# A change to a kernel

A Trainium2 kernel in Tile for eight cores. Each change is traced through the code before it is run; then its result is given, and at the end why.

## The inputs

From the reference program:

~~~python
D_MODEL = 1024
BATCH = 1
SEQ = 2048
DEPTH = 2
DEC_BATCH = 1
DEC_SEQ = 256
PAST_LEN = 128
N_MIXERS = 2
N_ATTN_LAYERS = (DEPTH + 1) // 2
N_FNET_LAYERS = DEPTH // 2
DA_HEADS = 8
DA_HEAD_DIM = D_MODEL // DA_HEADS // 2
DA_V_DIM = 2 * DA_HEAD_DIM
FN_GROUPS = 8
FN_GROUP_DIM = D_MODEL // FN_GROUPS
Q_BLOCK = 128
EPS = 1e-6
SUBLN_EPS = 1e-5
LAMBDA_STD = 0.1
kernel_name = "diffattn_fnet_interleaved_encoder"
_drawn_inputs = setup_float32
def setup_float32(seed: int = 0) -> dict:
    key = jax.random.key(0)
    ks = jax.random.split(key, 16)
    D = D_MODEL
    na, nf = N_ATTN_LAYERS, N_FNET_LAYERS
    nrm = jax.random.normal
    return {
        "x_prompt": nrm(ks[0], (BATCH, SEQ, D), jnp.float32),
        "x_sample": nrm(ks[1], (DEC_BATCH, DEC_SEQ, D), jnp.float32),
        "attn_norm": 1.0 + 0.01 * nrm(ks[2], (na, D), jnp.float32),
        "attn_w_in": nrm(ks[3], (na, D, 4 * D), jnp.float32) * D ** -0.5,
        "attn_lambda_q1": LAMBDA_STD * nrm(ks[4], (na, DA_HEAD_DIM), jnp.float32),
        "attn_lambda_k1": LAMBDA_STD * nrm(ks[5], (na, DA_HEAD_DIM), jnp.float32),
        "attn_lambda_q2": LAMBDA_STD * nrm(ks[6], (na, DA_HEAD_DIM), jnp.float32),
        "attn_lambda_k2": LAMBDA_STD * nrm(ks[7], (na, DA_HEAD_DIM), jnp.float32),
        "attn_subln": 1.0 + 0.01 * nrm(ks[8], (na, DA_V_DIM), jnp.float32),
        "attn_w_out": nrm(ks[9], (na, D, D), jnp.float32) * D ** -0.5,
        "fnet_norm": 1.0 + 0.01 * nrm(ks[10], (nf, D), jnp.float32),
        "fnet_w_in": nrm(ks[11], (nf, D, 2 * D), jnp.float32) * D ** -0.5,
        "fnet_w_out": nrm(ks[12], (nf, D, D), jnp.float32) * D ** -0.5,
        "final_norm": 1.0 + 0.01 * nrm(ks[13], (D,), jnp.float32),
    }
def setup_float32(seed=0):
    import zlib
    import numpy as np
    out = dict(_drawn_inputs(seed))
    spreads = {}
    factors = {'attn_norm': 5.878,
     'attn_lambda_k1': 3.78,
     'attn_lambda_q2': 3.988,
     'attn_subln': 8.0,
     'fnet_norm': 8.0,
     'final_norm': 5.483}
    for name, (base, spread) in spreads.items():
        noise = np.random.default_rng([zlib.crc32(name.encode()), seed]).standard_normal(out[name].shape)
        drawn = base * np.exp(spread * noise) if base else spread * noise
        out[name] = __import__('jax').numpy.asarray(drawn.astype(out[name].dtype))
    for name, factor in factors.items():
        out[name] = (out[name] * factor).astype(out[name].dtype)
    return out
def setup_inputs():
    return {k: jnp.asarray(v).astype(jnp.bfloat16) for k, v in setup_float32(0).items()}
~~~

## The kernel

This version passes the check below.

~~~python
import numpy as np
import concourse.bass as bass
from concourse import mybir
from concourse.libnrt import PhysicalAddress
from concourse.replica_groups import logical_to_physical_core_id, get_dma_mask_from_physical
F32, F16, BF = mybir.dt.float32, mybir.dt.float16, mybir.dt.bfloat16
ALU = mybir.AluOpType
AF = mybir.ActivationFunctionType
GROUPS = [list(range(8))]
S = 2048
SS = 256
T = S + SS
D = 1024
KT = 8
OWN = 288
def input_shard_spec():
    return {}
def _tables():
    k2 = np.arange(128)
    ang = 2 * np.pi * np.outer(k2, k2) / 128
    cs = np.concatenate([np.cos(ang), np.sin(ang)], 1) / 16.0
    csn = np.stack([cs, -cs], 1)
    s = np.arange(1024)
    m = np.arange(512)
    ae = 2 * np.pi * (np.outer(s, 2 * m) % 2048) / 2048
    ao = 2 * np.pi * (np.outer(s, 2 * m + 1) % 2048) / 2048
    df = np.stack([np.cos(ae), np.sin(ae), np.cos(ao), np.sin(ao)], 1) / 64.0
    df = df.reshape(8, 128, 4, 512).transpose(1, 0, 2, 3)
    ny = ((-1.0) ** np.arange(128) / 64.0).reshape(128, 1)
    s2 = np.arange(256)
    a2 = 2 * np.pi * (np.outer(s2, s2) % 256) / 256
    sc = 8.0 / np.sqrt(256.0 * 128.0)
    ds = np.stack([np.cos(a2), -np.sin(a2)], 1) * sc
    ds = ds.reshape(2, 128, 2, 256).transpose(1, 0, 2, 3)
    slopes = np.repeat((8.0 * 2.0 ** -(np.arange(8) + 1.0))[:, None], 128, 1)[:, :, None]
    f16 = lambda a: np.ascontiguousarray(a).astype(np.float16)
    return dict(csn=f16(csn), df=f16(df), ny=f16(ny), ds=f16(ds),
                slopes=np.ascontiguousarray(slopes).astype(np.float32),
                idh=np.eye(128, dtype=np.float16),
                m32=np.ascontiguousarray((np.arange(128)[:, None] % 32 == np.arange(128)[None, :] % 32) / 1024.0).astype(np.float32))
def kernel(tc, ins, outs):
    nc = tc.nc
    ENG = mybir.EngineType
    with tc.manual_schedule(engines={ENG.PE, ENG.DVE, ENG.Activation, ENG.SP, ENG.Pool}):
        _body(tc, ins, outs)
def _body(tc, ins, outs):
    nc = tc.nc
    from contextlib import ExitStack
    ENG = mybir.EngineType
    tb = {k: nc.inline_tensor(v, name="tab_" + k) for k, v in _tables().items()}
    PSUM = bass.MemoryType.PSUM
    xp, xs = ins["x_prompt"], ins["x_sample"]
    w_in = ins["attn_w_in"]
    pid_a = nc.scalar.partition_id()
    pid_g = nc.gpsimd.partition_id()
    def after(dma, inst, reason):
        tc.add_manual_dep(dma.ins, inst.ins.name, mybir.DependencyInfo(mybir.DependencyClass.Sync, mybir.DependencyReason.DATA), reason=reason)
    def opened(outs_, sems):
        x = tc.collective(replica_groups=GROUPS, shared_outs=outs_, sems=sems)
        return x, x.__enter__()
    def a2a(cc, k, dst, src):
        inc = cc.remote_dma_broadcast_einops(dst[:], src[:], remote_sem=cc.sems[k], rearrange="R P S F -> S P R F")
        cc.wait_inc(cc.sems[k], inc, acquire=[dst[:]])
    with ExitStack() as es, nc.allow_non_contiguous_dma(reason="small loads"):
        per = es.enter_context(tc.sbuf_pool(name="per", bufs=1))
        att = es.enter_context(tc.sbuf_pool(name="att", bufs=1))
        ones_bf = per.tile([128, 128], BF, name="ones_bf")
        nc.vector.memset(ones_bf[:], 1.0)
        ones_f = per.tile([128, 128], F32, name="ones_f")
        nc.vector.memset(ones_f[:], 1.0)
        nhalf = per.tile([128, 18], F32, name="nhalf")
        nc.vector.memset(nhalf[:], -0.5)
        epsx = per.tile([128, 1], F32, name="epsx")
        nc.vector.memset(epsx[:], 1e-6)
        idh = per.tile([128, 128], F16, name="idh")
        idb = per.tile([128, 128], BF, name="idb")
        qT = att.tile([128, T], F16, name="qT")
        kT = att.tile([128, T], F16, name="kT")
        V = att.tile([128, 18, 129], F16, name="V")
        zg = att.tile([128, 18, 128], F16, name="zg")
        bias = att.tile([128, 3968], F16, name="bias")
        xown = per.tile([128, KT, OWN], BF, name="xown")
        slope = per.tile([128, 1], F32, name="slope")
        neglam = per.tile([128, 1], F32, name="neglam")
        gsub = per.tile([128, 1], F32, name="gsub")
        gf = per.tile([128, KT], F32, name="gf")
        gab = per.tile([128, KT], BF, name="gab")
        gfb = per.tile([128, KT], BF, name="gfb")
        gsb = per.tile([128, 1], BF, name="gsb")
        lamv = per.tile([128, 4, 64], BF, name="lamv")
        rc = per.tile([128, 18], F32, name="rc")
        rch = per.tile([128, 18], F32, name="rch")
        rsS = per.tile([128, SS], F32, name="rsS")
        send1 = per.tile([128, 8, OWN], F16, name="send1")
        xw = es.enter_context(tc.sbuf_pool(name="xw", bufs=1))
        xT = xw.tile([128, KT, T], BF, name="xT")
        wg = xw.tile([128, KT, 4, 128], F16, name="wg")
        late = es.enter_context(tc.sbuf_pool(name="late", bufs=1, reuse_waits="tile"))
        wo = late.tile([128, KT, D], BF, name="wo")
        wo_src = ins["attn_w_out"][0].rearrange("(t p) c -> p t c", p=128)
        wi_src = ins["fnet_w_in"][0].rearrange("(t p) c -> p t c", p=128)
        with tc.tile_pool(name="aps", bufs=1, space=PSUM) as ap, tc.sbuf_pool(name="atw", bufs=1, reuse_waits="tile") as aw:
            big = lambda: ap.tile([128, 1024], F32, name="sp", bufs=3)
            bank = lambda shape=(128, 512), dt=F32: ap.tile(list(shape), dt, name="ob", bufs=2)
            rs = aw.tile([128, S], F32, name="rs")
            def load_w(eng, pid, j):
                wb = aw.tile([128, KT, 128], BF, name="wb%d" % j, tag="ost", bufs=2)
                eng.dma_start(out=wb[:], in_=w_in[0, :, bass.ds(pid * 128 + j * 1024, 128)].rearrange("(t p) c -> p t c", p=128))
                return wb
            wbs = {}
            nc.gpsimd.dma_start(out=slope[:], in_=tb["slopes"][bass.ds(pid_g, 1), :, :].rearrange("a p o -> (a p) o"))
            nc.scalar.dma_start(out=gab[:], in_=ins["attn_norm"][0].rearrange("(t p) -> p t", p=128))
            for j in (1, 0):
                wbs[j] = load_w(nc.scalar, pid_a, j)
            nc.scalar.preload_act_table_set("natural_log_exp_and_others")
            for o, n in ((0, 256), (256, 256), (512, 512), (1024, 512), (1536, 512)):
                nc.sync.dma_start(out=xT[:, :, o:o + n], in_=xp[0, o:o + n, :], transpose=True)
            pid_s = nc.sync.partition_id()
            nc.sync.dma_start(out=xT[:, :, 2048:2304], in_=xs[0], transpose=True)
            wbs[3] = load_w(nc.sync, pid_s, 3)
            for i, nm in enumerate(("attn_lambda_q1", "attn_lambda_k1", "attn_lambda_q2", "attn_lambda_k2")):
                nc.sync.dma_start(out=lamv[:, i, :], in_=ins[nm][0:1, :].to_broadcast([128, 64]))
            nc.sync.dma_start(out=gsb[:], in_=ins["attn_subln"].rearrange("o p -> p o"))
            nc.sync.dma_start(out=idh[:], in_=tb["idh"][:])
            nc.sync.dma_start(out=gfb[:], in_=ins["fnet_norm"][0].rearrange("(t p) -> p t", p=128))
            bm = aw.tile([128, 2, 128], F16, name="bm", tag="y", bufs=2)
            nc.gpsimd.iota(bm[:, 0], pattern=[[-1, 128]], base=0, channel_multiplier=1, allow_small_or_imprecise_dtypes=True)
            nc.gpsimd.iota(bm[:, 1], pattern=[[1, 128]], base=0, channel_multiplier=-1, allow_small_or_imprecise_dtypes=True)
            nc.gpsimd.iota(bias[:, 0:1920], pattern=[[-1, 1920]], base=1920, channel_multiplier=1, allow_small_or_imprecise_dtypes=True)
            nc.gpsimd.iota(bias[:, 2048:3968], pattern=[[1, 1920]], base=128, channel_multiplier=-1, allow_small_or_imprecise_dtypes=True)
            nc.vector.tensor_tensor(bias[:, 1920:2048], bm[:, 0], bm[:, 1], op=ALU.max)
            nc.gpsimd.memset(V[:, :, 128:129], 1.0)
            warm = aw.tile([128, 512], BF, name="warm", tag="sqj", bufs=2)
            nc.vector.memset(warm[:], 0.0)
            wp = bank()
            for i in range(9):
                nc.tensor.matmul(wp[:], ones_bf[:], warm[:], start=True, stop=True)
            kq0, k12 = big(), big()
            kp = [kq0[:, 0:512], k12[:, 0:512], k12[:, 512:1024], None]
            qp0 = kq0[:, 512:1024]
            sqs = {}
            sss = {}
            def proj(out, j, o, n, ts=range(KT)):
                for t in ts:
                    nc.tensor.matmul(out, wg[:, t, j, :], xT[:, t, o:o + n], start=t == 0, stop=t == KT - 1)
            def fold_w(eng, j):
                eng.tensor_mul(wg[:, :, j, :], wbs[j][:], gab[:].unsqueeze(2).to_broadcast([128, KT, 128]))
            def squares(ci, o, n, tags=("pt", "pt")):
                if n == 512:
                    lo, hi = [aw.tile([128, 4, 512], BF, name="sq%d" % i, tag=tags[i], bufs=7 if tags[i] == "pt" else 3) for i in range(2)]
                else:
                    sq = aw.tile([128, KT, n], BF, name="sqS", tag="p", bufs=3)
                    lo, hi = sq[:, 0:4, :], sq[:, 4:8, :]
                nc.vector.tensor_mul(lo[:, 0:4, :], xT[:, 0:4, o:o + n], xT[:, 0:4, o:o + n])
                nc.scalar.activation(hi[:, 0:3, :], xT[:, 4:7, o:o + n], AF.Square)
                nc.gpsimd.tensor_mul(hi[:, 3, :], xT[:, 7, o:o + n], xT[:, 7, o:o + n])
                sqs[ci] = (lo, hi)
            def rstd(ci, n, out):
                ss = bank()
                i = 0
                for part in sqs[ci]:
                    for t in range(4):
                        nc.tensor.matmul(ss[:, :n], ones_bf[:], part[:, t, :], start=i == 0, stop=i == 7)
                        i += 1
                def act():
                    nc.scalar.activation(out, ss[:, :n], AF.Ln, scale=1.0 / D, bias=epsx[:, 0:1])
                    nc.scalar.activation(out, out, AF.Exp, scale=-0.5)
                return act
            def columns(src, b0, nb):
                sc = bank((128, 16))
                for b in range(nb):
                    nc.tensor.matmul(sc[:, b:b + 1], src[0:1, 128 * b:128 * b + 128], ones_f[0:1, 0:1], start=True, stop=True)
                nc.vector.tensor_copy(rc[:, b0:b0 + nb], sc[:, :nb])
                nc.gpsimd.tensor_scalar(rch[:, b0:b0 + nb], rc[:, b0:b0 + nb], scalar1=0.5, scalar2=None, op0=ALU.mult)
            def k_out(ci, ps, n=512, r=None):
                o = 512 * ci
                nc.vector.tensor_mul(kT[:, o:o + n], ps, rs[:, o:o + n] if r is None else r)
            def q_out(ci, ps, n=512, r=None):
                o = 512 * ci
                nc.vector.scalar_tensor_tensor(qT[:, o:o + n], ps, -1.0, rs[:, o:o + n] if r is None else r, op0=ALU.mult, op1=ALU.mult)
            rsl = lambda ci: rs[:, 512 * ci:512 * ci + 512]
            fold_w(nc.vector, 1)
            fold_w(nc.gpsimd, 0)
            for h in (0, 256):
                proj(kq0[:, h:h + 256], 1, h, 256)
                proj(kq0[:, 512 + h:768 + h], 0, h, 256)
            squares(0, 0, 512)
            act = rstd(0, 512, rsl(0))
            squares(1, 512, 512)
            act()
            proj(kp[1], 1, 512, 512)
            act = rstd(1, 512, rsl(1))
            k_out(0, kp[0])
            q_out(0, qp0)
            nc.vector.tensor_scalar(bias[:], bias[:], scalar1=slope[:, 0:1], scalar2=None, op0=ALU.mult)
            act()
            squares(2, 1024, 512)
            proj(kp[2], 1, 1024, 512)
            k_out(1, kp[1])
            wbs[2] = load_w(nc.scalar, pid_a, 2)
            def scores(t, c):
                sps = [big(), big()]
                for h in (0, 512):
                    for m in range(2):
                        k0 = c * 1024 + h
                        nc.tensor.matmul(sps[m][:, h:h + 512], qT[64 * m:64 * m + 64, t * 128:t * 128 + 128],
                                         kT[64 * m:64 * m + 64, k0:k0 + 512], start=True, stop=True)
                return sps
            PT, OS, SB, MX, ost = {}, {}, {}, {}, {}
            groups = [[0, 1, 2, 3], [4, 5, 6, 7], [8, 9, 10], [16, 17], [11, 12, 13], [14], [15]]
            group_of = {t: g for g in groups for t in g}
            TAIL = (11, 14, 15)
            def ttr(t, c, m, sp):
                if t not in SB:
                    SB[t] = [aw.tile([128, 2048], F32, name="sb", bufs=4) for _ in range(2)]
                    MX[t] = aw.tile([128, 2, 2], F32, name="mx", bufs=4)
                mx = MX[t]
                bo = 1920 - 128 * t + c * 1024
                nc.vector.tensor_tensor_reduce(
                    out=SB[t][m][:, c * 1024:c * 1024 + 1024], in0=sp[:], in1=bias[:, bo:bo + 1024], scale=0.125,
                    scalar=3e38 if c == 0 else mx[:, m, 0:1], op0=ALU.add, op1=ALU.min, accum_out=mx[:, m, c:c + 1])
            def softmax(t, m, split=1):
                p = aw.tile([128, 2048], F16, name="p", bufs=3)
                pt = aw.tile([128, 16, 128], F16, name="pt", bufs=7)
                n = 2048 // split
                for i in range(split):
                    nc.scalar.activation(p[:, n * i:n * i + n], SB[t][m][:, n * i:n * i + n], AF.Exp, scale=-1.0, bias=MX[t][:, m, 1:2])
                    nc.sync.dma_start_transpose(out=pt[:, 16 // split * i:16 // split * (i + 1), :], in_=p[:, n * i:n * i + n])
                PT[t, m] = pt
            events = {}
            def later(n, f):
                events.setdefault(half[0] + n, []).append(f)
            half = [0]
            pend = []
            def evac(f):
                if False:
                    pend.append(f)
                else:
                    f()
            def vz_units(kind, blks):
                hold = {}
                nb, b0 = len(blks), blks[0]
                j = 2 if kind == "v" else 3
                def unit(i):
                    if i == 0:
                        hold["ps"] = bank((128, 2, 128))
                    b = blks[i]
                    for t in range(KT):
                        nc.tensor.matmul(hold["ps"][:, i, :], xT[:, t, b * 128:b * 128 + 128], wg[:, t, j, :], start=t == 0, stop=t == KT - 1)
                    if i == nb - 1:
                        evac(drain)
                def drain():
                    ps = hold["ps"]
                    if kind == "v":
                        for k in range(nb):
                            nc.scalar.activation(V[:, b0 + k, 0:128], ps[:, k], AF.Copy, scale=rc[:, b0 + k:b0 + k + 1])
                        return
                    raw = aw.tile([128, 2, 128], F32, name="raw", bufs=4)
                    nc.scalar.copy(raw[:, :nb], ps[:, :nb])
                    sc = rc[:, b0:b0 + nb].unsqueeze(2).to_broadcast([128, nb, 128])
                    th = aw.tile([128, 2, 128], F16, name="th", bufs=3)
                    for k in range(nb):
                        nc.scalar.activation(th[:, k], ps[:, k], AF.Tanh, scale=rch[:, b0 + k:b0 + k + 1])
                    def rest():
                        nc.gpsimd.tensor_mul(raw[:, :nb], raw[:, :nb], sc)
                        nc.gpsimd.tensor_mul(th[:, :nb], th[:, :nb], raw[:, :nb])
                        nc.gpsimd.tensor_add(zg[:, b0:b0 + nb], th[:, :nb], raw[:, :nb])
                    later(1, rest)
                return lambda: [unit(i) for i in range(nb)]
            def q_units(ci):
                def unit(h):
                    ps = bank((128, 256))
                    o = 512 * ci + 256 * h
                    proj(ps[:], 0, o, 256)
                    evac(lambda: nc.vector.scalar_tensor_tensor(qT[:, o:o + 256], ps[:], -1.0, rs[:, o:o + 256], op0=ALU.mult, op1=ALU.mult))
                return [lambda: unit(0), lambda: unit(1)]
            def sample_kq_units():
                def u2():
                    ps = bank((128, 256))
                    proj(ps[:], 1, 2048, 256)
                    evac(lambda: k_out(4, ps[:], 256, rsS[:]))
                def u3():
                    ps = bank((128, 256))
                    proj(ps[:], 0, 2048, 256)
                    evac(lambda: q_out(4, ps[:], 256, rsS[:]))
                return [u2, u3]
            def pv_units(t):
                def mk(m, k0):
                    def f():
                        if m == 0 and k0 == 0:
                            OS[t] = bank((128, 2, 129))
                        for kb in range(k0, k0 + 8):
                            nc.tensor.matmul(OS[t][:, m, :], PT[t, m][:, kb, :], V[:, kb, :], start=kb == 0, stop=kb == 15)
                        if m == 1 and k0 == 8:
                            pv_done(t)
                    return f
                return [mk(m, k0) for m in range(2) for k0 in (0, 8)]
            def pv_done(t):
                g = group_of[t]
                if t in (14, 15):
                    group_done(g, OS[t][:].unsqueeze(1))
                    return
                def drain():
                    if t == g[0]:
                        ost[g[0]] = aw.tile([128, 4, 2, 129], F32, name="ost", bufs=2)
                    nc.scalar.copy(ost[g[0]][:, t - g[0]], OS[t][:])
                    if t == g[-1]:
                        group_done(g, ost[g[0]])
                evac(drain)
            def group_done(g, O):
                n = len(g)
                hold = {}
                zb = zg[:, g[0]:g[0] + n]
                def c1():
                    r = aw.tile([128, 4, 2], F32, name="r", bufs=2)
                    nc.vector.reciprocal(r[:, :n], O[:, :n, :, 128])
                    nc.vector.tensor_scalar(r[:, :n, 1], r[:, :n, 1], scalar1=neglam[:, 0:1], scalar2=None, op0=ALU.mult)
                    dd = aw.tile([128, 4, 128], F32, name="dd", bufs=2)
                    if g[0] in TAIL:
                        for i in range(n):
                            nc.vector.tensor_scalar(dd[:, i], O[:, i, 0, 0:128], scalar1=r[:, i, 0:1], scalar2=None, op0=ALU.mult)
                        for i in range(n):
                            nc.vector.scalar_tensor_tensor(dd[:, i], O[:, i, 1, 0:128], r[:, i, 1:2], dd[:, i], op0=ALU.mult, op1=ALU.add)
                    else:
                        pr = aw.tile([128, 4, 2, 128], F32, name="pr", bufs=1)
                        nc.gpsimd.tensor_mul(pr[:, :n], O[:, :n, :, 0:128], r[:, :n].unsqueeze(3).to_broadcast([128, n, 2, 128]))
                        nc.gpsimd.tensor_add(dd[:, :n], pr[:, :n, 0], pr[:, :n, 1])
                        nc.gpsimd.tensor_mul(pr[:, :n, 0], dd[:, :n], dd[:, :n])
                        hold["pr"] = pr
                    hold["dd"] = dd
                def c2():
                    dd = hold["dd"]
                    st = aw.tile([128, 4], F32, name="st", bufs=2)
                    rr = aw.tile([128, 4], F32, name="rr", bufs=2)
                    y = aw.tile([128, 4, 128], F16, name="y", bufs=2)
                    hold["y"] = y
                    if g[0] in TAIL:
                        sqj = aw.tile([128, 128], F32, name="sqj", bufs=2)
                        for i in range(n):
                            nc.vector.tensor_tensor_reduce(out=sqj[:], in0=dd[:, i], in1=dd[:, i], scale=1.0 / 128, scalar=1e-5,
                                                           op0=ALU.mult, op1=ALU.add, accum_out=st[:, i:i + 1])
                    else:
                        nc.vector.tensor_reduce(st[:, :n], hold["pr"][:, :n, 0], axis=mybir.AxisListType.X, op=ALU.add)
                        nc.vector.tensor_scalar(st[:, :n], st[:, :n], scalar1=1.0 / 128, scalar2=1e-5, op0=ALU.mult, op1=ALU.add)
                    nc.gpsimd.tensor_tensor(rr[:, :n], st[:, :n], nhalf[:, :n], op=ALU.pow)
                    if g[0] in TAIL:
                        for i in range(n):
                            nc.vector.scalar_tensor_tensor(y[:, i], dd[:, i], rr[:, i:i + 1], zb[:, i], op0=ALU.mult, op1=ALU.mult)
                    else:
                        nc.gpsimd.tensor_mul(dd[:, :n], dd[:, :n], rr[:, :n].unsqueeze(2).to_broadcast([128, n, 128]))
                        nc.gpsimd.tensor_mul(y[:, :n], dd[:, :n], zb)
                def c3():
                    yp = bank((128, 4, 128), F16)
                    for i in range(n):
                        nc.tensor.transpose(yp[:, i], hold["y"][:, i], idh[:])
                    def drain():
                        if g[0] >= 16:
                            nc.scalar.activation(send1[:, :, 256:288], yp[:, 0:2].rearrange("p a (b c) -> p (a b) c", c=32), AF.Copy, scale=gsub[:, 0:1])
                        else:
                            half_, r0 = (0, g[0]) if g[0] < 8 else (128, g[0] - 8)
                            nc.scalar.activation(send1[:, r0:r0 + n, half_:half_ + 128], yp[:, :n], AF.Copy, scale=gsub[:, 0:1])
                    evac(drain)
                if g[0] in TAIL:
                    later(1, lambda: (c1(), c2()))
                    later(2, c3)
                else:
                    later(1, c1)
                    later(4, c2)
                    later(8, c3)
            def sample_scores():
                SB[16] = aw.tile([128, 2, 2, 256], F32, name="sbS", tag="sb", bufs=4)
                MX[16] = aw.tile([128, 2, 2], F32, name="mx", bufs=4)
                for t in (16, 17):
                    sp = big()
                    for m in range(2):
                        nc.tensor.matmul(sp[:, 512 * m:512 * m + 256], qT[64 * m:64 * m + 64, t * 128:t * 128 + 128],
                                         kT[64 * m:64 * m + 64, 2048:2304], start=True, stop=True)
                    for m in range(2):
                        bo = 1920 - 128 * (t - 16)
                        nc.vector.tensor_tensor_reduce(
                            out=SB[16][:, t - 16, m], in0=sp[:, 512 * m:512 * m + 256], in1=bias[:, bo:bo + 256], scale=0.125,
                            scalar=3e38, op0=ALU.add, op1=ALU.min, accum_out=MX[16][:, t - 16, m:m + 1])
            def sample_softmax():
                p = aw.tile([128, 2, 2, 256], F16, name="pS", tag="p", bufs=3)
                pt = aw.tile([128, 8, 128], F16, name="ptS", tag="pt", bufs=7)
                for t in range(2):
                    for m in range(2):
                        nc.scalar.activation(p[:, t, m], SB[16][:, t, m], AF.Exp, scale=-1.0, bias=MX[16][:, t, m:m + 1])
                nc.sync.dma_start_transpose(out=pt[:], in_=p[:].rearrange("p a b c -> p (a b c)"))
                PT[16] = pt
            def sample_pv_units():
                def mk(t):
                    def f():
                        OS[t] = bank((128, 2, 129))
                        for m in range(2):
                            for kb in range(2):
                                nc.tensor.matmul(OS[t][:, m, :], PT[16][:, 4 * (t - 16) + 2 * m + kb, :], V[:, 16 + kb, :], start=kb == 0, stop=kb == 1)
                        pv_done(t)
                    return f
                return [mk(16), mk(17)]
            vu = [vz_units("v", [b, b + 1]) for b in range(0, 18, 2)]
            zu = [vz_units("z", [b, b + 1]) for b in range(0, 18, 2)]
            others = vu[:8] + q_units(1) + zu[0:2] + q_units(2) + vu[8:] + sample_kq_units() + zu[2:4] + q_units(3) + zu[4:6] + zu[8:9] + zu[6:8]
            pvq = []
            def run(q, k):
                for _ in range(min(k, len(q))):
                    q.pop(0)()
            def lambdas():
                lj = aw.tile([128, 64], F32, name="lj", tag="sqj", bufs=2)
                ls = aw.tile([128, 2], F32, name="ls")
                for i in range(2):
                    nc.vector.tensor_tensor_reduce(out=lj[:], in0=lamv[:, 2 * i, :], in1=lamv[:, 2 * i + 1, :], scale=1.0, scalar=0.0,
                                                   op0=ALU.mult, op1=ALU.add, accum_out=ls[:, i:i + 1])
                nc.scalar.activation(ls[:], ls[:], AF.Exp)
                nc.vector.tensor_tensor(neglam[:], ls[:, 1:2], ls[:, 0:1], op=ALU.subtract)
                nc.vector.tensor_scalar(neglam[:], neglam[:], scalar1=-0.2, scalar2=None, op0=ALU.add)
            def pair(t, c):
                sps = scores(t, c)
                return lambda: [ttr(t, c, m, sps[m]) for m in range(2)]
            pair(0, 0)()
            squares(3, 1536, 512, ("pt", "p"))
            act = rstd(2, 512, rsl(2))
            act()
            kp[3] = bank()[:]
            proj(kp[3], 1, 1536, 512)
            k_out(2, kp[2])
            tt = pair(1, 0)
            act = rstd(3, 512, rsl(3))
            act()
            tt()
            columns(rs[:, 0:1536], 0, 12)
            fold_w(nc.vector, 2)
            k_out(3, kp[3])
            run(others, 1)
            columns(rs[:, 1536:2048], 12, 4)
            fold_w(nc.gpsimd, 3)
            nc.gpsimd.tensor_copy(idb[:], idh[:])
            nc.gpsimd.tensor_copy(gf[:], gfb[:])
            nc.gpsimd.tensor_scalar(gsub[:], gsb[:], scalar1=0.4, scalar2=None, op0=ALU.mult)
            half[0] = 2
            order = [(0, 0), (1, 0), (0, 1), (1, 1)] + [(t, s) for t in range(2, 16) for s in range(2)]
            wsteps = [(wo, wo_src, i, slice(0, D)) for i in range(KT)]
            for t in range(1, 16):
                for s in range(2):
                    h = half[0]
                    tt = pair(*order[h])
                    for f in events.pop(h, ()):
                        f()
                    tt()
                    if h == 2:
                        squares(4, 2048, 256)
                    if h == 3:
                        act = rstd(4, 256, rsS[:])
                        act()
                    if h == 4:
                        columns(rsS, 16, 2)
                    if t > 0:
                        softmax(t - 1, s)
                    late_, pend[:] = pend[:], []
                    for f in late_:
                        f()
                    if h == 21:
                        sample_softmax()
                    if h == 3:
                        lambdas()
                    if h == 19:
                        sample_scores()
                    if h == 16:
                        nc.gpsimd.tensor_copy(xown[:, :, 0:128], xT[:, :, bass.ds(pid_g * 128, 128)])
                        nc.gpsimd.tensor_copy(xown[:, :, 128:256], xT[:, :, bass.ds(pid_g * 128 + 1024, 128)])
                        nc.gpsimd.tensor_copy(xown[:, :, 256:288], xT[:, :, bass.ds(pid_g * 32 + 2048, 32)])
                    if s and t >= 2 and wsteps:
                        tl, src, i, cols = wsteps.pop(0)
                        nc.sync.dma_start(out=tl[:, i, cols], in_=src[:, i, cols])
                    if h == 29:
                        assert not others
                        wi = xw.tile([128, KT, 2 * D], BF, name="wi", tag="xT")
                    if h in (29, 30):
                        i = 2 * (h - 29)
                        nc.sync.dma_start(out=wi[:, i:i + 2, 0:D], in_=wi_src[:, i:i + 2, 0:D])
                    if t >= 3 and s == 0:
                        run(pv_units(t - 3), 4)
                    else:
                        run(others, {2: 2, 3: 3, 4: 3, 5: 3}.get(h, 2 if t in (5, 8, 10) else 1))
                    if h == 23:
                        run(sample_pv_units(), 2)
                    half[0] += 1
            for f in pend:
                f()
            half[0] = 32
            softmax(15, 0, 2)
            softmax(15, 1, 2)
            for i in (4, 6):
                nc.sync.dma_start(out=wi[:, i:i + 2, 0:D], in_=wi_src[:, i:i + 2, 0:D])
            for t, ms in ((13, (0, 1)), (14, (0, 1)), (15, (0, 1))):
                for m in ms:
                    for f in events.pop(half[0], ()):
                        f()
                    run(pv_units(t)[2 * m:2 * m + 2], 2)
                    half[0] += 1
            recv1 = att.tile([128, 8, OWN], F16, name="recv1", tag="V")
            x1, c1 = opened([recv1[:]], 1)
            while events:
                for f in events.pop(half[0], ()):
                    f()
                half[0] += 1
            a2a(c1, 0, recv1, send1)
            x1.__exit__(None, None, None)
        _post(tc, ins, outs, es, locals())
def _post(tc, ins, outs, es, env):
    nc = tc.nc
    ENG = mybir.EngineType
    PSUM = bass.MemoryType.PSUM
    names = ("tb", "att", "xw", "late", "wo", "wi", "wi_src", "recv1", "xown", "gf", "ones_bf", "epsx", "nhalf", "idb", "after", "opened", "a2a")
    (tb, att, xw, late, wo, wi, wi_src, recv1, xown, gf, ones_bf, epsx, nhalf, idb, after, opened, a2a) = [env[k] for k in names]
    post = es.enter_context(tc.sbuf_pool(name="post", bufs=1, reuse_waits="tile"))
    dft = post.tile([128, 8, 4, 512], F16, name="dft")
    wf = post.tile([128, KT, D], BF, name="wf")
    csn = post.tile([128, 2, 256], F16, name="csn")
    ny = post.tile([128, 1], F16, name="ny")
    dsm = post.tile([128, 2, 2, 256], F16, name="dsm")
    m32 = post.tile([128, 128], F32, name="m32")
    x2 = post.tile([128, KT, OWN], F32, name="x2")
    x2p = post.tile([128, KT, OWN], BF, name="x2p")
    xg = xw.tile([128, KT, OWN], BF, name="xg", tag="wg")
    send2 = att.tile([128, 8, OWN], F16, name="send2", tag="qT")
    recv2 = att.tile([128, 8, OWN], F16, name="recv2", tag="kT")
    sz = att.tile([128, 8, OWN], F16, name="sz", tag="zg")
    pp = es.enter_context(tc.tile_pool(name="pps", bufs=1, space=PSUM))
    b1 = lambda shape=(128, 512): pp.tile(list(shape), F32, name="b1", bufs=4)
    b2 = lambda: pp.tile([128, 512], F32, name="b2", bufs=4)
    def parity(dst, src):
        return (dst[:, 0:256].rearrange("p (two h i) -> p two h i", two=2, h=2),
                src[:, 0:256].rearrange("p (h i two) -> p two h i", h=2, two=2))
    x2c, c2 = opened([recv2[:]], 1)
    ss = b2()
    for c in range(KT):
        ps = b1()
        for h in range(KT):
            mm = nc.tensor.matmul(ps[:, :OWN], wo[:, h, c * 128:(c + 1) * 128], recv1[:, h, :], start=h == 0, stop=h == KT - 1)
        if c == 0:
            for tl, nm in ((csn, "csn"), (ny, "ny"), (dsm, "ds"), (m32, "m32")):
                after(nc.sync.dma_start(out=tl[:], in_=tb[nm][:]), mm, "after the first exchange")
            nc.sync.dma_start(out=dft[:, :, 0, :], in_=tb["df"][:, :, 0, :])
            nc.sync.dma_start(out=dft[:, :, 1, :], in_=tb["df"][:, :, 1, :])
            for t in range(0, KT, 4):
                nc.sync.dma_start(out=wi[:, t:t + 4, D:2 * D], in_=wi_src[:, t:t + 4, D:2 * D])
            nc.sync.dma_start(out=dft[:, :, 2, :], in_=tb["df"][:, :, 2, :])
            nc.sync.dma_start(out=dft[:, :, 3, :], in_=tb["df"][:, :, 3, :])
        nc.vector.tensor_add(x2[:, c, :], ps[:, :OWN], xown[:, c, :])
        nc.scalar.activation(xg[:, c, :], x2[:, c, :], AF.Copy, scale=gf[:, c:c + 1])
        sq = post.tile([128, OWN], BF, name="sq2", bufs=3)
        nc.scalar.activation(sq[:], x2[:, c, :], AF.Square)
        if c >= 1:
            nc.tensor.matmul(ss[:, :OWN], ones_bf[:], sqp[:], start=c == 1, stop=False)
        sqp = sq
        o, i = parity(x2p[:, c], x2[:, c])
        for two in range(2):
            nc.gpsimd.tensor_copy(o[:, two], i[:, two])
        nc.gpsimd.tensor_copy(x2p[:, c, 256:288], x2[:, c, 256:288])
    lnp = post.tile([128, OWN], F32, name="lnp")
    r2 = post.tile([128, OWN], F32, name="r2")
    nc.scalar.preload_act_table_set("natural_log_exp_and_others")
    def proj(c):
        ps = b1()
        for t in range(KT):
            mm = nc.tensor.matmul(ps[:, :OWN], wi[:, t, c * 128:(c + 1) * 128], xg[:, t, :], start=t == 0, stop=t == KT - 1)
        return ps, mm
    ups = []
    for g in range(8):
        ups.append(proj(g)[0])
        if g == 0:
            nc.tensor.matmul(ss[:, :OWN], ones_bf[:], sqp[:], start=False, stop=True)
            nc.scalar.activation(lnp[:], ss[:, :OWN], AF.Ln, scale=1.0 / D, bias=epsx[:, 0:1])
            nc.scalar.activation(r2[:], lnp[:], AF.Exp, scale=-0.5)
            nc.scalar.preload_act_table_set("exp_and_others")
        nc.vector.tensor_mul(send2[:, g, :], ups[g][:, :OWN], r2[:])
    a2a(c2, 0, recv2, send2)
    x2c.__exit__(None, None, None)
    def zproj(g):
        ps, mm = proj(8 + g)
        zn = post.tile([128, OWN], F16, name="zn", bufs=3)
        nc.vector.tensor_mul(zn[:], ps[:, :OWN], r2[:])
        th = post.tile([128, OWN], F16, name="th", bufs=3)
        nc.scalar.activation(th[:], zn[:], AF.Tanh, scale=0.5)
        o, i = parity(sz[:, g], th)
        _, j = parity(sz[:, g], zn)
        nc.vector.scalar_tensor_tensor(o, i, 1.0, j, op0=ALU.add, op1=ALU.mult)
        nc.vector.scalar_tensor_tensor(sz[:, g, 256:288], th[:, 256:288], 1.0, zn[:, 256:288], op0=ALU.add, op1=ALU.mult)
    for g in range(3):
        zproj(g)
    s3e = post.tile([128, 8, 160], BF, name="s3e")
    s3o = post.tile([128, 8, 128], BF, name="s3o")
    r3e = post.tile([128, 8, 160], BF, name="r3e")
    r3o = post.tile([128, 8, 128], BF, name="r3o")
    XA = post.tile([128, 2, 8, 256], F16, name="XA")
    XS = post.tile([128, 2, 256], F16, name="XS")
    us = post.tile([128, 256], F16, name="us")
    q = post.tile([128, 2, 512], F32, name="q")
    x3c, c3 = opened([r3e[:], r3o[:]], 2)
    nc.gpsimd.tensor_copy(us[:].rearrange("p (r i) -> p r i", r=8), recv2[:, :, 256:288])
    def group_dft(f):
        for R in range(0, 8, 2):
            xa = b1((128, 2, 256))
            for i in range(2):
                mm = nc.tensor.matmul(xa[:, i, :], recv2[:, R + i, 0:128], csn[:, 0, :], start=True, stop=False, skip_group_check=True)
                nc.tensor.matmul(xa[:, i, :], recv2[:, R + i, 128:256], csn[:, f, :], start=False, stop=True, skip_group_check=True)
            if R % 4:
                nc.scalar.copy(XA[:, f, R:R + 2], xa[:])
            else:
                nc.vector.tensor_copy(XA[:, f, R:R + 2], xa[:])
        return mm
    def seq_dft(par, misc):
        Q = b1()
        P = b1()
        for R in range(8):
            nc.tensor.matmul(Q[:], XA[:, par, R, 128:256], dft[:, R, 2 * par + 1, :], start=R == 0, stop=R == 7)
        nc.scalar.copy(q[:, par, :], Q[:])
        for R in range(8):
            nc.tensor.matmul(P[:], XA[:, par, R, 0:128], dft[:, R, 2 * par, :], start=R == 0, stop=R == 7)
        dst = (s3e, s3o)[par]
        qv = q[:, par, :]
        v = lambda a: a.rearrange("p (r i) -> p r i", i=64)
        nc.vector.tensor_sub(dst[:, :, 0:64], v(P[:]), v(qv))
        if par == 0:
            nc.vector.tensor_copy(dst[:, 0, 64:65], misc[:, 256:257])
            nc.vector.tensor_add(dst[:, 0, 65:128], P[:, 511:448:-1], qv[:, 511:448:-1])
            nc.vector.tensor_add(dst[:, 1:8, 64:128], v(P[:, 448:0:-1]), v(qv[:, 448:0:-1]))
        else:
            nc.vector.tensor_add(dst[:, :, 64:128], v(P[:, 511::-1]), v(qv[:, 511::-1]))
    mm = group_dft(0)
    for h in range(2):
        dd = nc.sync.dma_start(out=wf[:, 4 * h:4 * h + 4, :], in_=ins["fnet_w_out"][0].rearrange("(t p) c -> p t c", p=128)[:, 4 * h:4 * h + 4, :])
        after(dd, mm, "after the second exchange")
    xa = b1((128, 2, 256))
    for f in range(2):
        nc.tensor.matmul(xa[:, f, :], us[:, 128 * f:128 * f + 128], csn[:, 0, :], start=True, stop=True, skip_group_check=True)
    nc.scalar.copy(XS[:], xa[:])
    zproj(3)
    misc = b1()
    n = 0
    for t in range(2):
        for j in range(2):
            nc.tensor.matmul(misc[:, 0:256], XS[:, t, 128 * j:128 * j + 128], dsm[:, t, j, :], start=n == 0, stop=n == 3)
            n += 1
    for R in range(8):
        nc.tensor.matmul(misc[:, 256:257], XA[:, 0, R, 0:128], ny[:], start=R == 0, stop=R == 7, skip_group_check=True)
    nc.scalar.copy(s3e[:, :, 128:160], misc[:, 0:256].rearrange("p (r i) -> p r i", r=8))
    seq_dft(0, misc)
    a2a(c3, 0, r3e, s3e)
    for g in range(4, 8):
        zproj(g)
    group_dft(1)
    seq_dft(1, None)
    a2a(c3, 1, r3o, s3o)
    x3c.__exit__(None, None, None)
    gz = att.tile([128, 8, OWN], BF, name="gz", tag="qT")
    Y = att.tile([128, 2, D], BF, name="Y", tag="bias")
    YS = post.tile([128, 256], BF, name="YS")
    wbuf = late.tile([128, 8, D], BF, name="wbuf", tag="wo")
    xbuf = xw.tile([128, 8, D], BF, name="xbuf", tag="xT")
    GS = post.tile([128, 8, 256], BF, name="GS")
    fins = []
    fg = post.tile([128, D], BF, name="fg")
    nc.sync.dma_start(out=fg[:], in_=ins["final_norm"][None, :].to_broadcast([128, D]))
    fgS = post.tile([128, 256], BF, name="fgS")
    for j in range(4):
        nc.sync.dma_start(out=fgS[32 * j:32 * j + 32, :], in_=ins["final_norm"][None, 256 * j:256 * j + 256].to_broadcast([32, 256]))
    def residual(i):
        pair = [b2(), b2()]
        for c in range(KT):
            nc.tensor.matmul(pair[c // 4][:, c % 4 * 128:c % 4 * 128 + 128], x2p[:, c, 128 * i:128 * i + 128], idb[:], start=c % 4 == 0, stop=False, skip_group_check=True)
        fins.append(pair)
    def gate(lo, n, r3, c0):
        for h in range(2):
            nc.vector.tensor_mul(gz[:, 4 * h:4 * h + 4, lo:lo + n], r3[:, 4 * h:4 * h + 4, c0:c0 + n], sz[:, 4 * h:4 * h + 4, lo:lo + n])
    sts = [post.tile([128, 3], F32, name="fst%d" % i) for i in range(3)]
    def final_mm(i):
        ps = fins[i]
        for h in range(2):
            for g in range(8):
                nc.tensor.matmul(ps[h][:], gz[:, g, 128 * i:128 * i + 128], wf[:, g, h * 512:h * 512 + 512],
                                 start=False, stop=g == 7, skip_group_check=True)
            junk = post.tile([128, 512], BF, name="junk", bufs=2)
            nc.scalar.activation(junk[:], ps[h][:], AF.Square, accum_out=sts[i][:, h:h + 1])
    def final_norm(i):
        ps, st = fins[i], sts[i]
        nc.vector.tensor_add(st[:, 0:1], st[:, 0:1], st[:, 1:2])
        nc.vector.tensor_scalar(st[:, 0:1], st[:, 0:1], scalar1=1.0 / D, scalar2=1e-6, op0=ALU.mult, op1=ALU.add)
        nc.gpsimd.tensor_tensor(st[:, 2:3], st[:, 0:1], nhalf[:, 0:1], op=ALU.pow)
        for h in range(2):
            nc.vector.scalar_tensor_tensor(Y[:, i, 512 * h:512 * h + 512], ps[h][:], st[:, 2:3], fg[:, 512 * h:512 * h + 512], op0=ALU.mult, op1=ALU.mult)
    pS = [None]
    def sample_mm():
        ps = b1()
        pS[0] = ps
        for j in range(4):
            for c in range(2):
                nc.tensor.matmul(ps[32 * j:32 * j + 32, 128 * c:128 * c + 128], x2p[:, 2 * j + c, 256:288], idb[:], start=c == 0, stop=False,
                                 skip_group_check=True, tile_position=(0, 32 * j))
        for g in range(8):
            for j in range(4):
                nc.tensor.matmul(ps[32 * j:32 * j + 32, 0:256], gz[:, g, 256:288], wf[:, g, 256 * j:256 * j + 256], start=False, stop=g == 7,
                                 skip_group_check=True, tile_position=(0, 32 * j))
        junk = post.tile([128, 512], BF, name="junk", bufs=2)
        nc.scalar.activation(junk[:, 0:256], ps[:, 0:256], AF.Square, accum_out=sts[2][:, 0:1])
    def sample_norm():
        ps, st = pS[0], sts[2]
        nc.tensor.matmul(ps[:, 384:385], m32[:], st[:, 0:1], start=True, stop=True, skip_group_check=True)
        nc.vector.tensor_scalar(st[:, 1:2], ps[:, 384:385], scalar1=1e-6, scalar2=None, op0=ALU.add)
        nc.gpsimd.tensor_tensor(st[:, 2:3], st[:, 1:2], nhalf[:, 0:1], op=ALU.pow)
        nc.vector.scalar_tensor_tensor(YS[:], ps[:, 0:256], st[:, 2:3], fgS[:], op0=ALU.mult, op1=ALU.mult)
    parts = [(Y[:, 0, :], wbuf), (YS[:], GS), (Y[:, 1, :], xbuf)]
    whole = [wbuf, GS, xbuf]
    x4c, c4 = opened([w[:] for w in whole], 6)
    def send(k):
        src, G = parts[k]
        for arm in tc.SwitchCoreId([ENG.Pool], n=128):
            rank = arm.logical % 8
            node = int(arm) // 128
            phys = lambda r: logical_to_physical_core_id(arm.logical - rank + r, node)
            if rank != 0:
                dst = phys(0)
                pa = PhysicalAddress.from_phys(dst, node_id=node)
                c4.remote_dma(G[:, rank, :], src, remote_sem=c4.sems[2 * k + rank // 4], pid=pa.pnc, routing_id=pa.rid,
                              dma_engine_mask=get_dma_mask_from_physical(arm.pa.phys, dst))
            else:
                if k == 0:
                    c4.wait_entry_barrier(synchronizes=[w[:] for w in whole])
                for i, rs_ in enumerate((range(1, 4), range(4, 8))):
                    c4.wait_inc(c4.sems[2 * k + i], sum(bin(get_dma_mask_from_physical(phys(r), arm.pa.phys)).count("1") for r in rs_), acquire=[G[:, rs_[0]:rs_[-1] + 1, :]])
    residual(0)
    residual(1)
    gate(0, 128, r3e, 0)
    gate(256, 32, r3e, 128)
    final_mm(0)
    sample_mm()
    gate(128, 128, r3o, 0)
    final_norm(0)
    send(0)
    sample_norm()
    send(1)
    final_mm(1)
    final_norm(1)
    send(2)
    x4c.__exit__(None, None, None)
    op = outs[0][0].rearrange("(h r i two) d -> two h i r d", h=2, r=8, two=2)
    osm = outs[1][0].rearrange("(r t) (j c) -> j t r c", r=8, j=4)
    with tc.If(nc.sync.partition_id() == 0):
        for k in range(3):
            src, G = parts[k]
            for r0, r1 in ((0, 1), (1, 4), (4, 8)):
                if k == 1:
                    for j in range(4):
                        v = slice(32 * j, 32 * j + 32)
                        nc.sync.dma_start(out=osm[j, :, r0:r1, :], in_=G[v, r0:r1, :] if r0 else YS[v].unsqueeze(1))
                else:
                    for h in range(2):
                        v = slice(64 * h, 64 * h + 64)
                        nc.sync.dma_start(out=op[k // 2, h, :, r0:r1, :], in_=G[v, r0:r1, :] if r0 else Y[v, k // 2, :].unsqueeze(1))
~~~

## The check

Each version is built for the chip and then run in the instruction-level simulator with its race detector on. The run must end, and the outputs must be finite and agree with the reference within bounds. A version can fail by a data race, a semaphore race, a deadlock, NaN or inf, wrong values, a read of memory that it has not written, or a refusal by the build. The simulator fills memory that was never written with NaN and refuses most reads of bytes that still belong to an earlier tile. Tile gives a tile its slot at its first write; tiles of one tag take their slots in the order in which the code first writes them, while other ready work may be reordered; a deadlock over slots is found when the kernel is built.

## Change 1, to the kernel above

~~~diff
--- before.py
+++ after.py
@@ -116,6 +116,7 @@
             for o, n in ((0, 256), (256, 256), (512, 512), (1024, 512), (1536, 512)):
                 nc.sync.dma_start(out=xT[:, :, o:o + n], in_=xp[0, o:o + n, :], transpose=True)
             pid_s = nc.sync.partition_id()
+            wbs[2] = load_w(nc.sync, pid_s, 2)
             nc.sync.dma_start(out=xT[:, :, 2048:2304], in_=xs[0], transpose=True)
             wbs[3] = load_w(nc.sync, pid_s, 3)
             for i, nm in enumerate(("attn_lambda_q1", "attn_lambda_k1", "attn_lambda_q2", "attn_lambda_k2")):
@@ -154,24 +155,26 @@
                 nc.vector.tensor_mul(lo[:, 0:4, :], xT[:, 0:4, o:o + n], xT[:, 0:4, o:o + n])
                 nc.scalar.activation(hi[:, 0:3, :], xT[:, 4:7, o:o + n], AF.Square)
                 nc.gpsimd.tensor_mul(hi[:, 3, :], xT[:, 7, o:o + n], xT[:, 7, o:o + n])
-                sqs[ci] = (lo, hi)
+                nc.vector.tensor_add(lo[:, 0:4, :], lo[:, 0:4, :], hi[:, 0:4, :])
+                sqs[ci] = lo
+            def rsqrt(out, ps):
+                nc.scalar.activation(out, ps, AF.Ln, scale=1.0 / D, bias=epsx[:, 0:1])
+                nc.scalar.activation(out, out, AF.Exp, scale=-0.5)
             def rstd(ci, n, out):
                 ss = bank()
-                i = 0
-                for part in sqs[ci]:
-                    for t in range(4):
-                        nc.tensor.matmul(ss[:, :n], ones_bf[:], part[:, t, :], start=i == 0, stop=i == 7)
-                        i += 1
-                def act():
-                    nc.scalar.activation(out, ss[:, :n], AF.Ln, scale=1.0 / D, bias=epsx[:, 0:1])
-                    nc.scalar.activation(out, out, AF.Exp, scale=-0.5)
-                return act
-            def columns(src, b0, nb):
+                for t in range(4):
+                    nc.tensor.matmul(ss[:, :n], ones_bf[:], sqs[ci][:, t, :], start=t == 0, stop=t == 3)
+                return lambda: rsqrt(out, ss[:, :n])
+            def columns(b0, nb):
                 sc = bank((128, 16))
                 for b in range(nb):
-                    nc.tensor.matmul(sc[:, b:b + 1], src[0:1, 128 * b:128 * b + 128], ones_f[0:1, 0:1], start=True, stop=True)
-                nc.vector.tensor_copy(rc[:, b0:b0 + nb], sc[:, :nb])
-                nc.gpsimd.tensor_scalar(rch[:, b0:b0 + nb], rc[:, b0:b0 + nb], scalar1=0.5, scalar2=None, op0=ALU.mult)
+                    ci, o = (b0 + b) // 4, 128 * ((b0 + b) % 4)
+                    for t in range(4):
+                        nc.tensor.matmul(sc[:, b:b + 1], sqs[ci][:, t, o:o + 128], ones_bf[:, 0:1], start=t == 0, stop=t == 3)
+                def act():
+                    rsqrt(rc[:, b0:b0 + nb], sc[:, :nb])
+                    nc.gpsimd.tensor_scalar(rch[:, b0:b0 + nb], rc[:, b0:b0 + nb], scalar1=0.5, scalar2=None, op0=ALU.mult)
+                return act
             def k_out(ci, ps, n=512, r=None):
                 o = 512 * ci
                 nc.vector.tensor_mul(kT[:, o:o + n], ps, rs[:, o:o + n] if r is None else r)
@@ -197,7 +200,7 @@
             squares(2, 1024, 512)
             proj(kp[2], 1, 1024, 512)
             k_out(1, kp[1])
-            wbs[2] = load_w(nc.scalar, pid_a, 2)
+            colA = columns(0, 8)
             def scores(t, c):
                 sps = [big(), big()]
                 for h in (0, 512):
@@ -428,11 +431,12 @@
             act = rstd(3, 512, rsl(3))
             act()
             tt()
-            columns(rs[:, 0:1536], 0, 12)
             fold_w(nc.vector, 2)
+            colA()
+            colB = columns(8, 8)
+            run(others, 1)
+            colB()
             k_out(3, kp[3])
-            run(others, 1)
-            columns(rs[:, 1536:2048], 12, 4)
             fold_w(nc.gpsimd, 3)
             nc.gpsimd.tensor_copy(idb[:], idh[:])
             nc.gpsimd.tensor_copy(gf[:], gfb[:])
@@ -453,7 +457,7 @@
                         act = rstd(4, 256, rsS[:])
                         act()
                     if h == 4:
-                        columns(rsS, 16, 2)
+                        columns(16, 2)()
                     if t > 0:
                         softmax(t - 1, s)
                     late_, pend[:] = pend[:], []
~~~

### Trace

1. The hunks in order.
 - Load hunk: `wbs[2] = load_w(nc.sync, pid_s, 2)` now goes ahead of the `xs[0]` transpose; tag "ost", bufs=2.
 - `squares`: a DVE `tensor_add` folds `hi` into `lo`, and `sqs[ci]` becomes `lo` alone (tags "pt", "p").
 - `rstd`: four matmuls instead of eight, plus a `rsqrt` helper.
 - `columns`: reads `sqs` and not `rs`, writes a "ob" bank, and returns a closure holding the ACT evacuation and the gpsimd halving.
 - After `k_out(1, kp[1])`: the old scalar load of `wbs[2]` goes and `colA = columns(0, 8)` comes.
 - Start sequence: `colA()`, `colB = columns(8, 8)`, `run(others, 1)`, `colB()`, then `k_out(3, kp[3])`.
 - h == 4: `columns(16, 2)()`.

2. Load hunk. Tag "ost" has two slots. First writes are now wb1, wb0 (scalar queue), wb2, wb3 (sync queue). wb2 takes wb1's slot after `fold_w(nc.vector, 1)`; wb3 takes wb0's after `fold_w(nc.gpsimd, 0)`. Does either fold wait on something behind wb2 on the sync queue? They need wb1 or wb0 and `gab`, all loaded from the scalar queue. DVE before its fold runs memsets and the `bias` max, fed by iotas. Gpsimd before its fold runs iotas, a memset and the `slope` DMA. Nothing there needs the sample transpose or `idh`. `fold_w(nc.vector, 2)` reads `wbs[2]` under the same dictionary key. This part closes.

3. `squares`. For ci=0..3, `lo` and `hi` are [128,4,512] BF tiles. DVE writes `lo[:, 0:4, :]`, ACT writes `hi[:, 0:3, :]`, gpsimd writes `hi[:, 3, :]`, so all eight planes are written before the add. The add is elementwise in place with equal shapes, all in SBUF. For n=256, `lo` is `sq[:, 0:4, :]` and `hi` is `sq[:, 4:8, :]`, again fully written. Is there a cycle through the DVE wait? At `squares(1)` DVE waits for that ACT Square, which has only the table preload and `squares(0)` ahead of it besides DMA starts, and for gpsimd, which has the iotas, the memset and the `slope` DMA of step 2, its fold and `squares(0)` ahead. No.

4. Slots of "pt" (7): squares 0, 1 and 2 take two each, and squares 3 takes one for `lo`, with its `hi` in "p". That makes 7. The `lo` tiles now live until the `columns` matmuls, but the next "pt" tile is `softmax(0, 0)`, later than `columns(8, 8)`. The sample tile in "p" (3) is written at h=2; softmax takes two more at h=2 and h=3; `columns(16, 2)` stands ahead of the softmax of h=4. No shortage here.

5. `columns` arithmetic. lhsT is `sqs[ci][:, t, o:o + 128]` (128 by 128, BF) and rhs is `ones_bf[:, 0:1]`, giving [128,1] per block: the sum of squares per token. For b0=0, b=7: ci=1, o=384. For b0=8, b=7: ci=3, o=384. For b0=16: ci=4, o=0 and 128, inside 256. Each column's group is completed before the next `start=True` clears the bank's bits, and the Trainium skill's PSUM page says the clear leaves data alone, so finished columns survive. `rsqrt` then gives the same quantity that the old code copied out of `rs`. Values agree up to bf16 rounding of the square sums. Closed.

6. Now the "ob" banks: `bank()` has bufs=2, each one PSUM bank. "sp" has 3 tiles of 4 KiB, six banks, so all eight are taken. First writes in code order from the projections on: ss0, ss1, scA (`columns(0, 8)`), ss2, kp3, ss3, scB, then V0 (first of `others`).
 - ss0 and ss1 are evacuated by `act()` calls that stand before scA.
 - scA takes a slot, call it X. Its only reader is `colA()`, not yet issued.
 - ss2 takes Y. Its `act()` comes at once and frees Y.
 - `kp[3] = bank()[:]` takes Y. Its reader is `k_out(3, kp[3])`, issued after `colB()`.
 - `act = rstd(3, 512, rsl(3))` needs a third live tile, ss3.

7. Can X or Y be freed before ss3's first matmul?
 - Y: `k_out(3, kp[3])` multiplies by `rs[:, 1536:2048]`, which is written by ss3's own `act()`. So Y cannot be freed before ss3 has been computed, on any order.
 - X: `colA()` performs the Ln that reads scA. It needs only scA, `epsx` and `rc`, so by data alone it could run early. In the code it comes after `act()` of ss3, `tt()` and `fold_w(nc.vector, 2)`.
 
 The two ACT instructions of ss3 therefore precede scA's Ln on ACT. The kernel runs under `tc.manual_schedule(engines={ENG.PE, ENG.DVE, ENG.Activation, ENG.SP, ENG.Pool})`, which includes Activation; the staggered `act` closures are written to place ACT work by hand. With code order kept, ACT stops at ss3's Ln, waiting for ss3's matmuls; PE stops at ss3's first matmul, waiting for X or Y; X needs a later ACT instruction, and Y needs ss3 itself. That is a closed cycle.

8. Does the passing code have three live tiles at that point? There `columns(rs[:, 0:1536], 0, 12)` came after ss3's `act()`, and its copy followed its matmuls directly. At ss3 only kp3 was live, and ss2's slot was free. The extra live bank is new.

9. The next place: V0 is allocated with kp3 and scB live. scB's evacuation `colB()` follows V0's ACT drain, so X alone would close a cycle. Y can be freed by `k_out(3, kp[3])` on DVE, whose predecessor `fold_w(nc.vector, 2)` does not need V0, so this second place has a way out. `columns(16, 2)()` evacuates at once and adds no long-lived bank.

10. Remaining places. `rc[:, 0:8]` is written by `colA()` ahead of V0's drain on ACT. `rch` is written by gpsimd before the z drains read it. `rc[:, 16:18]` is written at h=4, before the sample blocks `vu[8:]`. No unwritten read appears.

11. Weighing. No value, race or space fault was found. The fault is the third live "ob" tile at `rstd(3, ...)`: scA is held for `colA()` and kp3 for `k_out(3)`, with two banks. The one escape would be the builder lifting scA's Ln ahead of ss3's on ACT, which the manual schedule over Activation speaks against. The forecast is a deadlock over PSUM slots, found when the kernel is built.

Verdict before the run: it deadlocks (chance of passing: 9 in 100).

### Result

The version deadlocked.

~~~text
concourse.bass_interp.DeadlockException: Deadlock detected!
Tile ob_356 (needed by I-357, InstMatmult from kernel.py::166) is waiting for a slot of tag 'ob' (without tag= or offset=, a tile's tag is its name) of pool 'aps' (bufs=2); all of that tag's slots are held by ob_283, ob_340.
If the tiles on a line above must be live at the same time, raise bufs= for their tag or give some of them another tag.
Core 0, ins I-358, InstMatmult from kernel.py::166 deadlocked waiting for instruction I-357, InstMatmult from kernel.py::166 to start in instruction I-358
Core 0, ins I-359, InstMatmult from kernel.py::166 deadlocked waiting for instruction I-358, InstMatmult from kernel.py::166 to start in instruction I-359
Core 0, ins I-361, InstActivation from kernel.py::161 deadlocked waiting for instruction I-360, InstMatmult from kernel.py::166 to complete in instruction I-361
Core 0, ins I-362, InstActivation from kernel.py::162 deadlocked waiting for instruction I-361, InstActivation from kernel.py::161 to complete in instruction I-362
Core 0, ins I-369, InstActivation from kernel.py::161 deadlocked waiting for instruction I-362, InstActivation from kernel.py::162 to start in instruction I-369
Core 0, ins I-370, InstActivation from kernel.py::162 deadlocked waiting for instruction I-369, InstActivation from kernel.py::161 to complete in instruction I-370
Core 0, ins I-371, InstTensorScalarPtr from kernel.py::176 deadlocked waiting for instruction I-370, InstActivation from kernel.py::162 to complete in instruction I-371
Core 0, ins I-373, InstMatmult from kernel.py::173 deadlocked waiting for instruction I-357, InstMatmult from kernel.py::166 to start in instruction I-373
Core 0, ins I-373, InstMatmult from kernel.py::173 deadlocked waiting for instruction I-360, InstMatmult from /
~~~

## Trying a fix

Steps 6 to 8 found it. `ob_356` is ss3, wanted by I-357 (line 166, `rstd`). The holders `ob_283` and `ob_340` match scA and kp3. I-369 (line 161) is `colA()`'s Ln, queued behind ss3's I-361 and I-362. The message is cut at the end.

~~~diff
--- before.py
+++ after.py
@@ -425,4 +425,5 @@
             act = rstd(2, 512, rsl(2))
             act()
+            colA()
             kp[3] = bank()[:]
             proj(kp[3], 1, 1536, 512)
@@ -433,8 +434,7 @@
             tt()
             fold_w(nc.vector, 2)
-            colA()
             colB = columns(8, 8)
+            colB()
             run(others, 1)
-            colB()
             k_out(3, kp[3])
             fold_w(nc.gpsimd, 3)
~~~

`colA()` now frees scA before kp3 and ss3 are written, so ss3 has a bank beside kp3. `colB()` frees scB before the first V bank, which no longer depends on `k_out(3, kp[3])`. At most two "ob" tiles are then needed at once. ACT reads only banks whose matmuls stand earlier on PE. The remaining risk is a hidden fault in the longer-lived square tiles, or the extra bf16 rounding; neither count nor arithmetic shows one. Chance of passing: 87 in 100.

The patched version passed the check.

The run confirms that the ordering cycle is gone; the patched version was not run on a chip. The patch cures the fault for the check and keeps the new `columns` arithmetic. It gives up the delay of `colA()` past chunk 3, and the first V unit between `columns(8, 8)` and `colB()`. No run tested that second move alone.

## Why change 1 failed

A tile of a tag with all slots held waits for a release, and it waits for ever when every release that could free a slot needs the waiting tile, by data (`k_out(3, kp[3])`) or behind other work in its engine's order (`colA()`). The first half comes from the message, the second from its waits together with the code's order. Before the change, in the code up to the first V unit, each evacuation stood before the next bank was wanted, except that of `kp[3]`, so a slot was free at each new bank.

On a chip. The build stops while the instructions are being ordered, so no program exists and nothing reaches a chip.

The trace in hindsight. The forecast was right. Steps 6 and 7 decided it, with the "ob" tiles listed in first-write order and the third live one found at `rstd(3, ...)`. The result settles the doubt left in step 11: the builder does not lift the Ln of `colA()` ahead of chunk 3's. Until then that point rested on reading `tc.manual_schedule` as keeping code order on Activation. The second place, step 9, was found to have a way out through `k_out(3, kp[3])`; no run tested it alone, and the patched version removes the need for it by calling `colB()` before the first V unit.

To carry over. When a change splits a PSUM producer from its evacuation with a closure, list the tiles of that tag in first-write order and count those live at each new one against `bufs`; where all slots are held, check that at least one release needs the new tile neither by data nor through the work ahead of it in its engine's fixed order.
